# A change to a kernel

A Trainium2 kernel in raw Bass. Each change is traced through the code before it is run; then its result is given, and at the end why.

## The inputs

From the reference program:

~~~python
D_MODEL = 4096
BATCH = 1
SEQ = 256
DEPTH = 1
MEM_LEN = 256
HEAD_DIM = 128
DIL_GROUPS = ((128, 1), (512, 4), (2048, 16))
ATTN_WIDTH = 3 * D_MODEL // 8
CONV_WIDTH = 3 * D_MODEL // 8
XATTN_WIDTH = D_MODEL // 4
MIX_WIDTH = ATTN_WIDTH + CONV_WIDTH + XATTN_WIDTH
N_ATTN_HEADS = ATTN_WIDTH // HEAD_DIM
HEADS_PER_DIL = N_ATTN_HEADS // len(DIL_GROUPS)
N_XATTN_HEADS = 4
XATTN_HEAD_DIM = XATTN_WIDTH // N_XATTN_HEADS
CONV_K = 3
IN_COLS = 4 * ATTN_WIDTH + 4 * CONV_WIDTH + 2 * XATTN_WIDTH
BLOCK = 128
ROPE_THETA = 10000.0
EPS = 1e-6
NEG_INF = -1e30
kernel_name = "hybrid_dilated_conv_memory_layer"
_drawn_inputs = setup_inputs
def setup_inputs(seed: int = 0) -> dict:
    key = jax.random.key(seed)
    ks = jax.random.split(key, 10)
    f32 = jnp.float32
    x = jax.random.normal(ks[0], (BATCH, SEQ, D_MODEL), f32)
    mem = jax.random.normal(ks[1], (BATCH, MEM_LEN, D_MODEL), f32)
    pre_norm = 1.0 + 0.05 * jax.random.normal(ks[2], (DEPTH, D_MODEL), f32)
    w_in = jax.random.normal(ks[3], (DEPTH, D_MODEL, IN_COLS), f32) * D_MODEL ** -0.5
    conv_w = jax.random.normal(ks[4], (DEPTH, CONV_K, CONV_WIDTH), f32) * CONV_K ** -0.5
    mem_norm = 1.0 + 0.05 * jax.random.normal(ks[5], (DEPTH, D_MODEL), f32)
    w_mem_kv = jax.random.normal(ks[6], (DEPTH, D_MODEL, 2 * XATTN_WIDTH), f32) * D_MODEL ** -0.5
    w_out = jax.random.normal(ks[7], (DEPTH, MIX_WIDTH, D_MODEL), f32) * MIX_WIDTH ** -0.5
    post_norm = 1.0 + 0.05 * jax.random.normal(ks[8], (DEPTH, D_MODEL), f32)
    return {"x": x, "mem": mem, "pre_norm": pre_norm, "w_in": w_in, "conv_w": conv_w,
            "mem_norm": mem_norm, "w_mem_kv": w_mem_kv, "w_out": w_out,
            "post_norm": post_norm}
def setup_inputs(seed=0):
    import zlib
    import numpy as np
    out = dict(_drawn_inputs(seed))
    spreads = {}
    factors = {'mem_norm': 8.0}
    for name, (base, spread) in spreads.items():
        noise = np.random.default_rng([zlib.crc32(name.encode()), seed]).standard_normal(out[name].shape)
        drawn = base * np.exp(spread * noise) if base else spread * noise
        out[name] = __import__('jax').numpy.asarray(drawn.astype(out[name].dtype))
    for name, factor in factors.items():
        out[name] = (out[name] * factor).astype(out[name].dtype)
    return out
~~~

## The kernel

This version passes the check below. Parts that the changes do not touch are left out, as marked.

~~~python
import concourse.bass as bass
from concourse import mybir
from contextlib import ExitStack
F32 = mybir.dt.float32
F32R = mybir.dt.float32r
ALU = mybir.AluOpType
ACT = mybir.ActivationFunctionType
AX_X = mybir.AxisListType.X
P = 128
D = 4096
HALVES = 2
TOK = 256
KT = D // P
COLS = 512
RING = 4
CH = 16
MEM_CHUNKS = D // COLS
ATTN_W = CONV_W = 3 * D // 8
X_W = D // 4
HEAD = 128
XHEAD = 256
DILS = 3
HPG = COLS // HEAD
XPG = COLS // XHEAD
KEYS = P + TOK
TAPS = 3
EPS = 1e-6
SCALE = float(HEAD) ** -0.5
XSCALE = float(XHEAD) ** -0.5
LOWEST = -3.0e38
G_MEM, G_X, G_ATTN, G_CONV, G_OUT, G_END = 0, 4, 8, 20, 32, 40
COL_X = 4 * ATTN_W + 4 * CONV_W
OUT_ORDER = [(j + 12) % CH for j in range(CH)]
IN_ORDER = list(range(CH))
Y_CONV, Y_X = ATTN_W // P, (ATTN_W + CONV_W) // P
FIRST_ITEMS = [("mem", 0)]
for _m in range(1, MEM_CHUNKS):
    FIRST_ITEMS += [("mem", _m), ("w", 2 * _m - 2), ("w", 2 * _m - 1)]
FIRST_ITEMS += [("w", CH - 2), ("w", CH - 1)]
MEM_AT = [FIRST_ITEMS.index(("mem", _m)) for _m in range(MEM_CHUNKS)]
OUT_COLS = 1024
OUT_PIECES = D // OUT_COLS
PE_CUT = 8
EW_CUT = 12
V_PRE, V_MEM, V_CONV = 0, KT, 2 * KT
N_VEC = 2 * KT + TAPS * CONV_W // P
def hybrid_layer(nc, x, mem, pre_norm, w_in, conv_w, mem_norm, w_mem_kv, w_out, post_norm,
                 ident_in, rope_local, rope_q, rope_mem, masks, out):
    x_t = x.rearrange("a (h p) d -> p (a h) d", p=P)
    mem_t = mem.rearrange("a (h p) d -> p (a h) d", p=P)
    out_t = out.rearrange("a (h p) d -> p (a h) d", p=P)
    w_in_t = w_in.rearrange("a (c t p) n -> p (a c) t n", t=2, p=P)
    w_mem_t = w_mem_kv.rearrange("a (c t p) n -> p (a c) t n", t=2, p=P)
    w_out_t = w_out.rearrange("a (c t p) n -> p (a c) t n", t=2, p=P)
    with ExitStack() as ctx:
        KB = 1024
        base = -(-nc.sbuf_base // 64) * 64
        def at(name, kb, shape, dt=F32):
            return nc.alloc_sbuf_tensor_at(name, shape, dt, offset=base + int(kb * KB))
        x_hi = at("x_hi", 0, [P, KT, TOK], F32R)
        x_lo = at("x_lo", 32, [P, KT, TOK], F32R)
        y_norm = at("y_norm", 0, [P, HALVES, D])
        x_res = at("x_res", 32, [P, HALVES, D])
        y_hi = at("y_hi", 64, [P, KT, TOK], F32R)
        y_lo = at("y_lo", 96, [P, KT, TOK], F32R)
# ... lines 66 to 77 left out
        sig = at("sig", 116, [P, HALVES, COLS])
        raw = at("raw", 128, [P, RING, 2, COLS])
        w_hi = at("w_hi", 144, [P, RING, 2, COLS], F32R)
        w_lo = at("w_lo", 160, [P, RING, 2, COLS], F32R)
        mk_t = at("mk_t", 176, [P, 2 * 4, TOK])
        mv_s = at("mv_s", 184, [P, HALVES, 2, COLS])
        att = at("att", 176, [P, DILS, HALVES, COLS])
        conv_p = at("conv_p", 188, [P, HALVES, COLS])
        x_raw = at("x_raw", 192, [P, HALVES, COLS])
        conv_y = at("conv_y", 192, [P, 4, TOK])
        rot = at("rot", 196, [P, HALVES, COLS])
        b_s = at("b_s", 196, [P, HALVES, COLS])
        rot2 = at("rot2", 200, [P, COLS])
        g_post = at("g_post", 176, [P, D])
        ident = at("ident", 202, [P, P])
        vecs = at("vecs", 202.5, [P, N_VEC])
        cs_mem = at("cs_mem", 203, [P, 2, HALVES, XHEAD // 2])
        vec_rows = at("vec_rows", 205, [N_VEC, P])
        st = at("st", 207, [P, 192])
        squares = at("squares", 205, [P, HALVES, COLS], mybir.dt.bfloat16)
        mem_sq, x_sq, y_sq = (st[:, o:o + 16].rearrange("p (h c) -> p h c", h=2) for o in (0, 16, 32))
        row_sum, row_ms, row_rms = st[:, 48:50], st[:, 50:52], st[:, 52:54]
        mem_rstd, x_rstd, x_nrstd, y_rstd = (st[:, o:o + 2] for o in (54, 56, 58, 60))
# ... lines 101 to 104 left out
        acc = ctx.enter_context(nc.psum_tensor("acc", [P, 2, HALVES, COLS], F32))
        work = ctx.enter_context(nc.psum_tensor("work", [P, 4, COLS], F32))
        def sem(name):
            return ctx.enter_context(nc.semaphore(name))
        raw_landed = [sem(f"raw_landed{s}") for s in range(RING)]
        slot_seen = sem("slot_seen")
        hi_ready, lo_ready, chunks_used = sem("hi_ready"), sem("lo_ready"), sem("chunks_used")
        acc_free = [sem("acc_free0"), sem("acc_free1")]
        const_landed, mem_tab_landed, tab_landed = sem("const_landed"), sem("mem_tab_landed"), sem("tab_landed")
        mask_landed, post_landed = sem("mask_landed"), sem("post_landed")
        vecs_turned, vecs_ready = sem("vecs_turned"), sem("vecs_ready")
        x_landed, x_turned, x_hi_ready, x_lo_ready = (
            sem("x_landed"), sem("x_turned"), sem("x_hi_ready"), sem("x_lo_ready"))
        rms_step, rstd_ready = sem("rms_step"), sem("rstd_ready")
        rot_step, rot_ready, turned, turned_copied = (
            sem("rot_step"), sem("rot_ready"), sem("turned"), sem("turned_copied"))
        max_ready, sum_kept = sem("max_ready"), sem("sum_kept")
        scored, masked, neg_ready, exp_ready = sem("scored"), sem("masked"), sem("neg_ready"), sem("exp_ready")
        inv_ready = sem("inv_ready")
        probs_turned, probs_copied, mixed = sem("probs_turned"), sem("probs_copied"), sem("mixed")
        z_exp, gate_step, gated = sem("z_exp"), sem("gate_step"), sem("gated")
        fin_turned, fin_hi, fin_lo = sem("fin_turned"), sem("fin_hi"), sem("fin_lo")
        fac_min = sem("fac_min")
        fac_step, fac_exp, fac_ready, att_scaled = (
            sem("fac_step"), sem("fac_exp"), sem("fac_ready"), sem("att_scaled"))
        p_turned, tap2_ready, tap1_ready, conv_ready, y_mul = (
            sem("p_turned"), sem("tap2_ready"), sem("tap1_ready"), sem("conv_ready"), sem("y_mul"))
        tile_done = sem("tile_done")
        sq_ready, y_ready, out_ready, out_landed = (
            sem("sq_ready"), sem("y_ready"), sem("out_ready"), sem("out_landed"))
        def chunk_no(n, j):
            return n * CH + (MEM_CHUNKS + j)
        def group_done(n):
            return n * CH + (MEM_CHUNKS + CH)
        def halves_out(n, par, halves):
            return n + (2 - par + halves)
        block = ctx.enter_context(nc.Block())
        @block.sync
        def _(sp):
            for c, (kind, m) in enumerate(FIRST_ITEMS):
                if c >= RING:
                    sp.wait_ge(lo_ready, c - (RING - 1))
                source = mem_t[:, :, m * COLS:(m + 1) * COLS] if kind == "mem" else w_mem_t[:, m, :, 0:COLS]
                sp.dma_start(raw[:, c % RING], source).then_inc(raw_landed[c % RING], 16)
            def load_group(n, weights, col, order):
                for j in range(CH):
                    s = j % RING
                    sp.wait_ge(lo_ready, chunk_no(n, j) - (RING - 1))
                    sp.sem_inc(slot_seen, 1)
                    sp.dma_start(raw[:, s], weights[:, order[j], :, bass.ds(col, COLS)]
                                 ).then_inc(raw_landed[s], 16)
            for n, col in ((1, X_W), (2, COLS), (3, X_W + COLS)):
                load_group(n, w_mem_t, col, IN_ORDER)
            with sp.Fori(0, 2) as i:
                load_group(i * 2 + G_X, w_in_t, i * COLS + COL_X, IN_ORDER)
                load_group(i * 2 + (G_X + 1), w_in_t, i * COLS + (COL_X + X_W), IN_ORDER)
            with sp.Fori(0, DILS) as i:
                for part in range(4):
                    load_group(i * 4 + (G_ATTN + part), w_in_t, i * COLS + part * ATTN_W, IN_ORDER)
            with sp.Fori(0, 3) as i:
                for step, part in enumerate((0, 2, 1, 3)):
                    load_group(i * 4 + (G_CONV + step), w_in_t,
                               i * COLS + (4 * ATTN_W + part * CONV_W), IN_ORDER)
            with sp.Fori(0, 8) as i:
                load_group(i + G_OUT, w_out_t, i * COLS, OUT_ORDER)
            pieces = 0
            for h in range(HALVES):
                for q in range(OUT_PIECES):
                    pieces += 1
                    sp.wait_ge(out_ready, pieces)
                    sp.dma_start(out_t[:, h, q * OUT_COLS:(q + 1) * OUT_COLS],
                                 y_norm[:, h, q * OUT_COLS:(q + 1) * OUT_COLS]).then_inc(out_landed, 16)
            sp.wait_ge(out_landed, 16 * pieces)
        @block.gpsimd
        def _(pool_q):
            pool_q.dma_start(cs_mem[:], rope_mem).then_inc(mem_tab_landed, 16)
            for m in range(MEM_CHUNKS):
                if m > 0:
                    pool_q.wait_ge(x_lo_ready, m)
                pool_q.dma_start(x_raw[:], x_t[:, :, m * COLS:(m + 1) * COLS]).then_inc(x_landed, 16)
            pool_q.wait_ge(chunks_used, group_done(G_X - 1))
            pool_q.dma_start(cs_q[:], rope_q).then_inc(tab_landed, 16)
            pool_q.dma_start(cs_local[:], rope_local).then_inc(tab_landed, 16)
            pool_q.dma_start(mask[:], masks[0]).then_inc(mask_landed, 16)
            for g in range(1, DILS):
                pool_q.wait_ge(masked, 4 * g)
                pool_q.dma_start(mask[:], masks[g]).then_inc(mask_landed, 16)
            pool_q.wait_ge(chunks_used, group_done(G_OUT - 1))
            pool_q.dma_start(x_res[:], x_t).then_inc(post_landed, 16)
            pool_q.wait_ge(fin_lo, 16)
            pool_q.dma_start(g_post[:], post_norm.partition_broadcast(P)).then_inc(post_landed, 16)
        @block.tensor
        def _(pe):
            def turn_piece(src, banks, done):
                for t in range(4):
                    for h in range(HALVES):
                        last = nc.tensor.transpose(
                            work[:, banks[t // 2], (t % 2) * TOK + h * P:(t % 2) * TOK + (h + 1) * P],
                            src[:, h, t * P:(t + 1) * P], ident[:])
                last.then_inc(done, 1)
            def chunks(n, par, first, last, hi, lo, order=IN_ORDER):
                for j in range(first, last):
                    s = j % RING
                    if j == 0:
                        pe.wait_ge(acc_free[par], halves_out(n, par, 0))
                    if order is OUT_ORDER and j == CH - 2:
                        pe.wait_ge(fin_lo, 16)
                    product(chunk_no(n, j), s, j, order[j], par, hi, lo)
            def product(c, s, j, rows, par, hi, lo, halves=range(HALVES), used=True):
                pe.wait_ge(hi_ready, c + 1)
                pe.wait_ge(lo_ready, c + 1)
                for t in range(2):
                    k = 2 * rows + t
                    for h in halves:
                        into, tok = acc[:, par, h], slice(h * P, (h + 1) * P)
                        start, stop = j == 0 and t == 0, j == CH - 1 and t == 1
                        nc.tensor.matmul(into, hi[:, k, tok], w_hi[:, s, t], start=start, stop=False)
                        nc.tensor.matmul(into, hi[:, k, tok], w_lo[:, s, t], start=False, stop=False)
                        mm = nc.tensor.matmul(into, lo[:, k, tok], w_hi[:, s, t], start=False, stop=stop)
                if used:
                    mm.then_inc(chunks_used, 1)
                return mm
            def turn_x(m):
                pe.wait_ge(x_landed, m * 16 + 16)
                turn_piece(x_raw, (2, 3), x_turned)
            def turn_rotated(r, banks):
                pe.wait_ge(rot_ready, r * 4 + 4)
                turn_piece(rot, banks, turned)
            def turn_final(src, banks, ready, count):
                pe.wait_ge(ready, count)
                turn_piece(src, banks, fin_turned)
            pe.wait_ge(const_landed, 64)
            nc.tensor.transpose(work[:, 0, 0:N_VEC], vec_rows[:], ident[0:N_VEC, 0:N_VEC]).then_inc(vecs_turned, 1)
            pe.wait_ge(vecs_ready, 1)
            for c, (kind, m) in enumerate(FIRST_ITEMS):
                if kind == "mem":
                    pe.wait_ge(raw_landed[c % RING], 16 * (c // RING + 1))
                    if m >= 2:
                        pe.wait_ge(lo_ready, MEM_AT[m - 2] + 1)
                    turn_piece(raw[:, c % RING], (0, 1) if m % 2 == 0 else (2, 3), chunks_used)
                else:
                    product(c, c % RING, m, m, 0, y_hi, y_lo)
            chunks(1, 1, 0, 1, y_hi, y_lo)
            turn_x(0)
            chunks(1, 1, 1, 4, y_hi, y_lo)
            turn_rotated(0, (0, 1))
            chunks(1, 1, 4, 7, y_hi, y_lo)
            turn_x(1)
            chunks(1, 1, 7, 11, y_hi, y_lo)
            turn_x(2)
            chunks(1, 1, 11, CH, y_hi, y_lo)
            chunks(2, 0, 0, 1, y_hi, y_lo)
            turn_x(3)
            chunks(2, 0, 1, 6, y_hi, y_lo)
            turn_x(4)
            chunks(2, 0, 6, 11, y_hi, y_lo)
            turn_x(5)
            chunks(2, 0, 11, CH, y_hi, y_lo)
            chunks(3, 1, 0, 1, y_hi, y_lo)
            turn_x(6)
            chunks(3, 1, 1, 4, y_hi, y_lo)
            turn_rotated(1, (0, 1))
            chunks(3, 1, 4, 9, y_hi, y_lo)
            turn_x(7)
            chunks(3, 1, 9, CH, y_hi, y_lo)
            pe.wait_ge(x_lo_ready, MEM_CHUNKS)
            chunks(G_X, 0, 0, PE_CUT, x_hi, x_lo)
            with pe.Fori(0, 2) as i:
                chunks(i * 2 + G_X, 0, PE_CUT, CH, x_hi, x_lo)
                n = i * 2 + (G_X + 1)
                chunks(n, 1, 0, 4, x_hi, x_lo)
                turn_rotated(i + 2, (0, 1))
                chunks(n, 1, 4, 6, x_hi, x_lo)
                pe.wait_ge(turned_copied, i * 2 + 6)
                for hd in range(XPG):
                    for q in range(HALVES):
                        for d in range(2):
                            mm = nc.tensor.matmul(
                                work[:, 2 + hd, q * TOK:(q + 1) * TOK],
                                q_t[:, 2 * hd + d, q * P:(q + 1) * P],
                                mk_t[:, bass.ds(i * 4 + (2 * hd + d), 1), :].rearrange("p a b -> p (a b)"),
# ... lines 286 to 288 left out
                for hd in range(XPG):
                    pe.wait_ge(exp_ready, i * 4 + (2 * hd + 2))
                    for kk in range(HALVES):
                        for q in range(HALVES):
# ... lines 293 to 296 left out
                chunks(n, 1, 8, 10, x_hi, x_lo)
                pe.wait_ge(probs_copied, i * 2 + 2)
                pe.wait_ge(acc_free[1], halves_out(G_X - 1, 1, 2))
                for q in range(HALVES):
                    for hd in range(XPG):
# ... lines 302 to 314 left out
            with pe.Fori(0, DILS) as i:
# ... lines 316 to 322 left out
                chunks(n + 2, 0, 4, 6, x_hi, x_lo)
                pe.wait_ge(turned_copied, i * 4 + 12)
                for hd in range(HPG):
                    nc.tensor.matmul(work[:, hd, 0:P], q_t[:, hd, 0:P], k_t[:, hd, 0:P],
# ... lines 327 to 330 left out
                for hd in range(HPG):
                    pe.wait_ge(exp_ready, i * 8 + (2 * hd + 10))
                    nc.tensor.transpose(work[:, hd, 0:P], probs[:, hd, 0:P], ident[:])
                    for kk in range(2):
# ... lines 335 to 338 left out
                chunks(n + 3, 1, 0, 5, x_hi, x_lo)
                pe.wait_ge(probs_copied, i * 4 + 8)
                pe.wait_ge(acc_free[0], halves_out(n + 2, 0, 2))
                for hd in range(HPG):
                    nc.tensor.matmul(work[:, 0, hd * HEAD:(hd + 1) * HEAD], probs_t[:, hd, 0:P],
# ... lines 344 to 355 left out
            def convolution(i, hi, lo, order):
                n = i * 4 + G_CONV
                chunks(n, 0, PE_CUT, CH, x_hi, x_lo)
                chunks(n + 1, 1, 0, 6, x_hi, x_lo)
                pe.wait_ge(att_scaled, i * 2 + 2)
                turn_piece(att_y, (0, 1), fin_turned)
                chunks(n + 1, 1, 6, CH, x_hi, x_lo)
                chunks(n + 2, 0, 0, 4, x_hi, x_lo)
                pe.wait_ge(acc_free[1], halves_out(n + 1, 1, 2))
                turn_piece(conv_p, (0, 1), p_turned)
                chunks(n + 2, 0, 4, CH, x_hi, x_lo)
# ... lines 367 to 372 left out
            convolution(2, y_hi, y_lo, OUT_ORDER)
            with pe.Fori(0, 3) as i:
                n = i * 2 + G_OUT
                chunks(n, 0, PE_CUT, CH, y_hi, y_lo, OUT_ORDER)
                chunks(n + 1, 1, 0, CH, y_hi, y_lo, OUT_ORDER)
                chunks(n + 2, 0, 0, PE_CUT, y_hi, y_lo, OUT_ORDER)
            chunks(G_END - 2, 0, PE_CUT, CH, y_hi, y_lo, OUT_ORDER)
            last = G_END - 1
            chunks(last, 1, 0, CH - RING, y_hi, y_lo, OUT_ORDER)
            for h in range(HALVES):
                for j in range(CH - RING, CH):
                    mm = product(chunk_no(last, j), j % RING, j, OUT_ORDER[j], 1, y_hi, y_lo, halves=[h], used=False)
                mm.then_inc(tile_done, 1)
        @block.scalar
        def _(act):
            def hi(n, first, last):
                for j in range(first, last):
                    s = j % RING
                    act.wait_ge(raw_landed[s], n * (16 * CH // RING) + 16 * ((MEM_CHUNKS + j) // RING + 1))
                    act.wait_ge(chunks_used, chunk_no(n, j) - (RING - 1))
                    nc.scalar.activation(w_hi[:, s], raw[:, s], ACT.Copy).then_inc(hi_ready, 1)
            def square_piece(m, src, sq):
                for h in range(HALVES):
                    nc.scalar.activation(squares[:, h], src[:, h], ACT.Square, accum_out=sq[:, h, m:m + 1])
            def split_piece(dst_hi, banks, gain, tile, done):
                for t in range(4):
                    last = nc.scalar.activation(
                        dst_hi[:, bass.ds(tile + t, 1), :].rearrange("p a b -> p (a b)"),
                        work[:, banks[t // 2], (t % 2) * TOK:(t % 2 + 1) * TOK], ACT.Copy,
                        scale=vecs[:, bass.ds(tile + (gain + t), 1)])
                last.then_inc(done, 1)
            def split_x(m):
                act.wait_ge(x_turned, m + 1)
                square_piece(m, x_raw, x_sq)
                split_piece(x_hi, (2, 3), V_PRE, m * 4, x_hi_ready)
            def copy_turned(r, banks, dst):
                act.wait_ge(turned, r + 1)
                for b in range(2):
                    nc.scalar.activation(dst[:, 2 * b:2 * b + 2], work[:, banks[b]].rearrange("p (a b) -> p a b", a=2),
                                         ACT.Copy).then_inc(turned_copied, 1)
            def evacuate(n, par, dst, rstd):
                act.wait_ge(chunks_used, group_done(n))
                for h in range(HALVES):
                    nc.scalar.activation(dst[h], acc[:, par, h], ACT.Copy, scale=rstd[:, h:h + 1]
                                         ).then_inc(acc_free[par], 1)
            def z_exps(n, par):
                act.wait_ge(chunks_used, group_done(n))
                for h in range(HALVES):
                    nc.scalar.activation(sig[:, h], acc[:, par, h], ACT.Exp, scale=x_nrstd[:, h:h + 1]
                                         ).then_inc(z_exp, 1)
            def final_hi(f, kt, banks):
                act.wait_ge(fin_turned, f + 1)
                for b in range(2):
                    nc.scalar.activation(y_hi[:, bass.ds(kt + 2 * b, 2), :],
                                         work[:, banks[b]].rearrange("p (a b) -> p a b", a=2),
                                         ACT.Copy).then_inc(fin_hi, 1)
            act.dma_start(ident[:], ident_in).then_inc(const_landed, 16)
            for first, rows in ((V_MEM, mem_norm.rearrange("a (k p) -> (a k) p", p=P)),
                                (V_PRE, pre_norm.rearrange("a (k p) -> (a k) p", p=P)),
                                (V_CONV, conv_w.rearrange("a t (k p) -> (a t k) p", p=P))):
                act.dma_start(vec_rows[first:first + rows.shape[0], :], rows).then_inc(const_landed, 16)
            for par in range(2):
                act.sem_inc(acc_free[par], 2)
            act.wait_ge(vecs_ready, 1)
            for c, (kind, m) in enumerate(FIRST_ITEMS):
                act.wait_ge(raw_landed[c % RING], 16 * (c // RING + 1))
                if kind == "mem":
                    if m > 0:
                        act.wait_ge(hi_ready, MEM_AT[m - 1] + 1)
                    square_piece(m, raw[:, c % RING], mem_sq)
                    act.wait_ge(chunks_used, c + 1)
                    split_piece(y_hi, (0, 1) if m % 2 == 0 else (2, 3), V_MEM, 4 * m, hi_ready)
                else:
                    if c >= RING:
                        act.wait_ge(chunks_used, c - (RING - 1))
                    nc.scalar.activation(w_hi[:, c % RING], raw[:, c % RING], ACT.Copy).then_inc(hi_ready, 1)
            hi(1, 0, 1)
            act.wait_ge(rms_step, 2)
            nc.scalar.activation(row_rms, row_ms, ACT.Sqrt).then_inc(rms_step, 1)
            hi(1, 1, 6)
            split_x(0)
            hi(1, 6, 8)
# ... lines 455 to 484 left out
            with act.Fori(0, 2) as i:
# ... lines 486 to 498 left out
                for hd in range(XPG):
                    act.wait_ge(probs_turned, i * 2 + (hd + 1))
                    nc.scalar.activation(xprobs_t[:, hd], work[:, hd].rearrange("p (a b) -> p a b", a=2),
                                         ACT.Copy).then_inc(probs_copied, 1)
                hi(n + 1, 12, CH)
                hi(n + 2, 0, 4)
# ... lines 505 to 540 left out
            with act.Fori(0, 3) as i:
# ... lines 542 to 561 left out
                for b in range(2):
                    act.wait_ge(y_mul, i * 2 + (b + 1))
                    nc.scalar.activation(y_hi[:, bass.ds(i * 4 + (Y_CONV + 2 * b), 2), :],
                                         conv_y[:, 2 * b:2 * b + 2], ACT.Copy).then_inc(fin_hi, 1)
                hi(n + 4, 10, EW_CUT)
            def square_rows(n, par, g):
                act.wait_ge(chunks_used, group_done(n))
                for h in range(HALVES):
                    nc.scalar.activation(squares[:, h], acc[:, par, h], ACT.Square,
                                         accum_out=y_sq[:, h, bass.ds(g, 1)]).then_inc(sq_ready, 1)
# ... lines 572 to 592 left out
        def _(dve):
            V = nc.vector
            def lo(n, first, last):
                for j in range(first, last):
                    s = j % RING
                    dve.wait_ge(hi_ready, chunk_no(n, j) + 1)
                    V.tensor_tensor(w_lo[:, s], raw[:, s], w_hi[:, s].bitcast(F32), ALU.subtract
                                    ).then_inc(lo_ready, 1)
            def split_piece(dst_hi, dst_lo, banks, gain, tile, done):
                for t in range(4):
                    last = V.scalar_tensor_tensor(
                        dst_lo[:, bass.ds(tile + t, 1), :].rearrange("p a b -> p (a b)"),
                        work[:, banks[t // 2], (t % 2) * TOK:(t % 2 + 1) * TOK],
                        vecs[:, bass.ds(tile + (gain + t), 1)],
                        dst_hi[:, bass.ds(tile + t, 1), :].rearrange("p a b -> p (a b)").bitcast(F32),
                        ALU.mult, ALU.subtract)
                last.then_inc(done, 1)
            def split_x(m):
                dve.wait_ge(x_hi_ready, m + 1)
                split_piece(x_hi, x_lo, (2, 3), V_PRE, m * 4, x_lo_ready)
            def mean_square(sq, step, halves=slice(0, HALVES)):
                V.tensor_reduce(row_sum[:, halves], sq[:, halves], AX_X, ALU.add).then_inc(rms_step, 1)
                dve.wait_ge(rms_step, step + 1)
                V.tensor_scalar(row_ms[:, halves], row_sum[:, halves], 1.0 / D, EPS, ALU.mult, ALU.add
                                ).then_inc(rms_step, 1)
            def rstd_of(rstd, step, halves=slice(0, HALVES)):
                dve.wait_ge(rms_step, step + 3)
                V.reciprocal(rstd[:, halves], row_rms[:, halves]).then_inc(rstd_ready, 1)
            def rotate(n, par, h, rr, cs, heads, half):
                rstd = (mem_rstd if cs is cs_mem else x_rstd)[:, h:h + 1]
                a = acc[:, par, h].rearrange("p (g s d) -> p g s d", g=heads, s=2)
                o = rot[:, h].rearrange("p (g s d) -> p g s d", g=heads, s=2)
                r2 = rot2[:, :].rearrange("p (s g d) -> p s g d", s=2, g=heads)
                cos = cs[:, 0, h].unsqueeze(1).to_broadcast([P, 2 * heads, half])
                sin = cs[:, 1, h].unsqueeze(1).to_broadcast([P, heads, half])
                dve.wait_ge(chunks_used, group_done(n))
                V.scalar_tensor_tensor(rot[:, h].rearrange("p (g d) -> p g d", d=half),
                                       acc[:, par, h].rearrange("p (g d) -> p g d", d=half),
# ... lines 631 to 636 left out
                dve.wait_ge(rot_step, rr * 2 + 2)
                V.tensor_tensor(o[:, :, 0], o[:, :, 0], r2[:, 0], ALU.subtract).then_inc(rot_ready, 1)
                dve.wait_ge(acc_free[par], halves_out(n, par, h + 1))
                V.tensor_tensor(o[:, :, 1], o[:, :, 1], r2[:, 1], ALU.add).then_inc(rot_ready, 1)
            def gate_front(zi):
                for h in range(HALVES):
                    dve.wait_ge(z_exp, zi * 2 + (h + 1))
                    V.tensor_scalar(sig[:, h], sig[:, h], 1.0, None, ALU.add).then_inc(gate_step, 1)
                for h in range(HALVES):
                    dve.wait_ge(gate_step, zi * 4 + (h + 1))
                    V.reciprocal(sig[:, h], sig[:, h]).then_inc(gate_step, 1)
            def gate_back(zi, n, par):
                for h in range(HALVES):
                    dve.wait_ge(gate_step, zi * 4 + (h + 3))
                    V.scalar_tensor_tensor(sig[:, h], acc[:, par, h], x_rstd[:, h:h + 1], sig[:, h],
                                           ALU.mult, ALU.mult).then_inc(acc_free[par], 1)
            def final_lo(f, kt, banks):
                for b in range(2):
                    dve.wait_ge(fin_hi, f * 2 + (b + 1))
                    V.tensor_tensor(y_lo[:, bass.ds(kt + 2 * b, 2), :],
                                    work[:, banks[b]].rearrange("p (a b) -> p a b", a=2),
                                    y_hi[:, bass.ds(kt + 2 * b, 2), :].bitcast(F32), ALU.subtract
                                    ).then_inc(fin_lo, 1)
            dve.wait_ge(vecs_turned, 1)
            V.tensor_copy(vecs[:], work[:, 0, 0:N_VEC]).then_inc(vecs_ready, 1)
            dve.wait_ge(vecs_ready, 1)
            for c, (kind, m) in enumerate(FIRST_ITEMS):
                dve.wait_ge(hi_ready, c + 1)
                if kind == "mem":
                    split_piece(y_hi, y_lo, (0, 1) if m % 2 == 0 else (2, 3), V_MEM, 4 * m, lo_ready)
                else:
                    V.tensor_tensor(w_lo[:, c % RING], raw[:, c % RING], w_hi[:, c % RING].bitcast(F32),
                                    ALU.subtract).then_inc(lo_ready, 1)
            mean_square(mem_sq, 0)
            lo(1, 0, 3)
            rstd_of(mem_rstd, 0)
            lo(1, 3, 4)
            dve.wait_ge(mem_tab_landed, 16)
            dve.wait_ge(rstd_ready, 1)
# ... lines 676 to 747 left out
            with dve.Fori(0, DILS) as i:
# ... lines 749 to 761 left out
                for hd in range(HPG):
                    dve.wait_ge(scored, i * 4 + (hd + 5))
                    V.tensor_tensor(probs[:, hd], work[:, hd, 0:KEYS], mask[:], ALU.add).then_inc(masked, 1)
                    if hd == 1:
                        lo(n + 2, 10, 11)
# ... lines 767 to 810 left out
            def tap(i, t, k, ready):
                shift = TAPS - 1 - k
                V.scalar_tensor_tensor(conv_y[:, t, shift:TOK],
                                       work[:, t // 2, (t % 2) * TOK:(t % 2 + 1) * TOK - shift],
                                       vecs[:, bass.ds(i * 4 + (V_CONV + k * (CONV_W // P) + t), 1)],
                                       conv_y[:, t, shift:TOK], ALU.mult, ALU.add).then_inc(ready, 1)
            with dve.Fori(0, 3) as i:
# ... lines 818 to 828 left out
                lo(n + 2, 0, 4)
                dve.wait_ge(chunks_used, group_done(n + 1))
                dve.wait_ge(acc_free[0], halves_out(n, 0, 2))
                for h in range(HALVES):
# ... lines 833 to 856 left out
                for b in range(2):
                    V.tensor_tensor(conv_y[:, 2 * b:2 * b + 2], conv_y[:, 2 * b:2 * b + 2],
                                    work[:, 2 + b].rearrange("p (a b) -> p a b", a=2), ALU.mult).then_inc(y_mul, 1)
                lo(n + 4, 9, 10)
                for b in range(2):
# ... lines 862 to 866 left out
            def gain_rows(n, par, g):
                for h in range(HALVES):
                    dve.wait_ge(sq_ready, g * 2 + (h + 1))
                    V.tensor_tensor(y_norm[:, h, bass.ds(g * COLS, COLS)], acc[:, par, h],
                                    g_post[:, bass.ds(g * COLS, COLS)], ALU.mult).then_inc(acc_free[par], 1)
# ... lines 872 to 897 left out
_INS = ['x', 'mem', 'pre_norm', 'w_in', 'conv_w', 'mem_norm', 'w_mem_kv', 'w_out', 'post_norm']
def _rope_table(first, dim):
    import numpy as np
    half = dim // 2
    inv = (np.float32(1.0) / (np.float32(10000.0) ** (np.arange(half, dtype=np.float32) / np.float32(half))))
    ang = (np.arange(first, first + TOK, dtype=np.float32)[:, None] * inv[None, :].astype(np.float32))
    both = np.stack([np.cos(ang), np.sin(ang)]).astype(np.float32)
    return np.ascontiguousarray(both.reshape(2, HALVES, P, half).transpose(2, 0, 1, 3))
def _mask_table():
    import numpy as np
    out = np.empty((DILS, P, KEYS), np.float32)
    for g, (window, dil) in enumerate(((128, 1), (512, 4), (2048, 16))):
        dist = np.arange(TOK)[:, None] - np.arange(TOK)[None, :]
        seen = (dist >= 0) & (dist <= window) & (dist % dil == 0)
        full = np.where(seen, np.float32(0), np.float32(-1e30))
        out[g, :, :P] = full[:P, :P]
        out[g, :, P:] = full[P:]
    return out
def kernel(**inputs):
# ... lines 917 to 928 left out
    for name, a in [(n, inputs[n]) for n in _INS] + list(consts.items()):
        a = _np.ascontiguousarray(a)
        arrays[f"in_{name}_dram"] = a
        args.append(nc.dram_tensor(f"in_{name}_dram", a.shape, mybir.dt.from_np(a.dtype), kind="ExternalInput").ap())
    args.append(nc.dram_tensor("out_0_dram", (1, TOK, D), F32, kind="ExternalOutput").ap())
# ... lines 934 to 937 left out
~~~

## The check

Each version is built for the chip and then run in the instruction-level simulator with its race detector on. The run must end, and the outputs must be finite and agree with the reference within bounds. A version can fail by a data race, a semaphore race, a deadlock, NaN or inf, wrong values, a read of memory that it has not written, or a refusal by the build. The simulator fills memory that was never written with NaN and refuses most reads of bytes that still belong to an earlier tile.

## Change 1, to the kernel above

~~~diff
--- before.py
+++ after.py
@@ -14,7 +14,7 @@
 COLS = 512
 RING = 4
 CH = 16
-MEM_CHUNKS = D // COLS
+PIECES = D // COLS
 ATTN_W = CONV_W = 3 * D // 8
 X_W = D // 4
 HEAD = 128
@@ -33,11 +33,6 @@
 OUT_ORDER = [(j + 12) % CH for j in range(CH)]
 IN_ORDER = list(range(CH))
 Y_CONV, Y_X = ATTN_W // P, (ATTN_W + CONV_W) // P
-FIRST_ITEMS = [("mem", 0)]
-for _m in range(1, MEM_CHUNKS):
-    FIRST_ITEMS += [("mem", _m), ("w", 2 * _m - 2), ("w", 2 * _m - 1)]
-FIRST_ITEMS += [("w", CH - 2), ("w", CH - 1)]
-MEM_AT = [FIRST_ITEMS.index(("mem", _m)) for _m in range(MEM_CHUNKS)]
 OUT_COLS = 1024
 OUT_PIECES = D // OUT_COLS
 PE_CUT = 8
@@ -83,7 +78,7 @@
         mv_s = at("mv_s", 184, [P, HALVES, 2, COLS])
         att = at("att", 176, [P, DILS, HALVES, COLS])
         conv_p = at("conv_p", 188, [P, HALVES, COLS])
-        x_raw = at("x_raw", 192, [P, HALVES, COLS])
+        piece = at("piece", 188, [P, 2, HALVES, COLS])
         conv_y = at("conv_y", 192, [P, 4, TOK])
         rot = at("rot", 196, [P, HALVES, COLS])
         b_s = at("b_s", 196, [P, HALVES, COLS])
@@ -110,11 +105,13 @@
         slot_seen = sem("slot_seen")
         hi_ready, lo_ready, chunks_used = sem("hi_ready"), sem("lo_ready"), sem("chunks_used")
         acc_free = [sem("acc_free0"), sem("acc_free1")]
+        vecs_landed = sem("vecs_landed")
         const_landed, mem_tab_landed, tab_landed = sem("const_landed"), sem("mem_tab_landed"), sem("tab_landed")
         mask_landed, post_landed = sem("mask_landed"), sem("post_landed")
         vecs_turned, vecs_ready = sem("vecs_turned"), sem("vecs_ready")
-        x_landed, x_turned, x_hi_ready, x_lo_ready = (
-            sem("x_landed"), sem("x_turned"), sem("x_hi_ready"), sem("x_lo_ready"))
+        first_landed = [sem("first_landed0"), sem("first_landed1")]
+        piece_landed = [sem("piece_landed0"), sem("piece_landed1")]
+        piece_turned, piece_hi, piece_lo = sem("piece_turned"), sem("piece_hi"), sem("piece_lo")
         rms_step, rstd_ready = sem("rms_step"), sem("rstd_ready")
         rot_step, rot_ready, turned, turned_copied = (
             sem("rot_step"), sem("rot_ready"), sem("turned"), sem("turned_copied"))
@@ -133,19 +130,33 @@
         sq_ready, y_ready, out_ready, out_landed = (
             sem("sq_ready"), sem("y_ready"), sem("out_ready"), sem("out_landed"))
         def chunk_no(n, j):
-            return n * CH + (MEM_CHUNKS + j)
+            return n * CH + j
         def group_done(n):
-            return n * CH + (MEM_CHUNKS + CH)
+            return n * CH + CH
+        def piece_slot(m):
+            return 1 - m % 2 if m < PIECES else 1
+        def piece_wait(eng, m):
+            if m < 2:
+                eng.wait_ge(first_landed[m], 16)
+            else:
+                loads = m // 2 if m < PIECES else PIECES // 2 + (m - PIECES)
+                eng.wait_ge(piece_landed[piece_slot(m)], 16 * loads)
+        def piece_source(m):
+            source = mem_t if m < PIECES else x_t
+            return source[:, :, m % PIECES * COLS:(m % PIECES + 1) * COLS]
         def halves_out(n, par, halves):
             return n + (2 - par + halves)
         block = ctx.enter_context(nc.Block())
         @block.sync
         def _(sp):
-            for c, (kind, m) in enumerate(FIRST_ITEMS):
-                if c >= RING:
-                    sp.wait_ge(lo_ready, c - (RING - 1))
-                source = mem_t[:, :, m * COLS:(m + 1) * COLS] if kind == "mem" else w_mem_t[:, m, :, 0:COLS]
-                sp.dma_start(raw[:, c % RING], source).then_inc(raw_landed[c % RING], 16)
+            sp.dma_start(ident[:], ident_in).then_inc(const_landed, 16)
+            for m in range(2):
+                sp.dma_start(piece[:, piece_slot(m)], piece_source(m)).then_inc(first_landed[m], 16)
+                sp.dma_start(raw[:, m], w_mem_t[:, m, :, 0:COLS]).then_inc(raw_landed[m], 16)
+            for j in range(2, CH):
+                if j >= RING:
+                    sp.wait_ge(lo_ready, j - (RING - 1))
+                sp.dma_start(raw[:, j % RING], w_mem_t[:, j, :, 0:COLS]).then_inc(raw_landed[j % RING], 16)
             def load_group(n, weights, col, order):
                 for j in range(CH):
                     s = j % RING
@@ -178,10 +189,10 @@
         @block.gpsimd
         def _(pool_q):
             pool_q.dma_start(cs_mem[:], rope_mem).then_inc(mem_tab_landed, 16)
-            for m in range(MEM_CHUNKS):
-                if m > 0:
-                    pool_q.wait_ge(x_lo_ready, m)
-                pool_q.dma_start(x_raw[:], x_t[:, :, m * COLS:(m + 1) * COLS]).then_inc(x_landed, 16)
+            for m in range(2, 2 * PIECES):
+                pool_q.wait_ge(piece_lo, m - 1 if m <= PIECES else m)
+                s = piece_slot(m)
+                pool_q.dma_start(piece[:, s], piece_source(m)).then_inc(piece_landed[s], 16)
             pool_q.wait_ge(chunks_used, group_done(G_X - 1))
             pool_q.dma_start(cs_q[:], rope_q).then_inc(tab_landed, 16)
             pool_q.dma_start(cs_local[:], rope_local).then_inc(tab_landed, 16)
@@ -209,6 +220,8 @@
                         pe.wait_ge(acc_free[par], halves_out(n, par, 0))
                     if order is OUT_ORDER and j == CH - 2:
                         pe.wait_ge(fin_lo, 16)
+                    if n is G_MEM and j % 2 == 0:
+                        pe.wait_ge(piece_lo, j // 2 + 1)
                     product(chunk_no(n, j), s, j, order[j], par, hi, lo)
             def product(c, s, j, rows, par, hi, lo, halves=range(HALVES), used=True):
                 pe.wait_ge(hi_ready, c + 1)
@@ -224,26 +237,30 @@
                 if used:
                     mm.then_inc(chunks_used, 1)
                 return mm
+            def turn_mem(m):
+                piece_wait(pe, m)
+                if 2 <= m < PIECES:
+                    pe.wait_ge(piece_lo, m - 1)
+                elif m > PIECES:
+                    pe.wait_ge(piece_lo, m)
+                turn_piece(piece[:, piece_slot(m)], (0, 1) if m < PIECES and m % 2 == 0 else (2, 3), piece_turned)
             def turn_x(m):
-                pe.wait_ge(x_landed, m * 16 + 16)
-                turn_piece(x_raw, (2, 3), x_turned)
+                turn_mem(PIECES + m)
             def turn_rotated(r, banks):
                 pe.wait_ge(rot_ready, r * 4 + 4)
                 turn_piece(rot, banks, turned)
             def turn_final(src, banks, ready, count):
                 pe.wait_ge(ready, count)
                 turn_piece(src, banks, fin_turned)
-            pe.wait_ge(const_landed, 64)
-            nc.tensor.transpose(work[:, 0, 0:N_VEC], vec_rows[:], ident[0:N_VEC, 0:N_VEC]).then_inc(vecs_turned, 1)
+            pe.wait_ge(const_landed, 16)
+            turn_mem(0)
+            pe.wait_ge(vecs_landed, 48)
+            nc.tensor.transpose(work[:, 2, 0:N_VEC], vec_rows[:], ident[0:N_VEC, 0:N_VEC]).then_inc(vecs_turned, 1)
             pe.wait_ge(vecs_ready, 1)
-            for c, (kind, m) in enumerate(FIRST_ITEMS):
-                if kind == "mem":
-                    pe.wait_ge(raw_landed[c % RING], 16 * (c // RING + 1))
-                    if m >= 2:
-                        pe.wait_ge(lo_ready, MEM_AT[m - 2] + 1)
-                    turn_piece(raw[:, c % RING], (0, 1) if m % 2 == 0 else (2, 3), chunks_used)
-                else:
-                    product(c, c % RING, m, m, 0, y_hi, y_lo)
+            for m in range(1, PIECES):
+                turn_mem(m)
+                chunks(0, 0, 2 * m - 2, 2 * m, y_hi, y_lo)
+            chunks(0, 0, CH - 2, CH, y_hi, y_lo)
             chunks(1, 1, 0, 1, y_hi, y_lo)
             turn_x(0)
             chunks(1, 1, 1, 4, y_hi, y_lo)
@@ -267,7 +284,7 @@
             chunks(3, 1, 4, 9, y_hi, y_lo)
             turn_x(7)
             chunks(3, 1, 9, CH, y_hi, y_lo)
-            pe.wait_ge(x_lo_ready, MEM_CHUNKS)
+            pe.wait_ge(piece_lo, 2 * PIECES)
             chunks(G_X, 0, 0, PE_CUT, x_hi, x_lo)
             with pe.Fori(0, 2) as i:
                 chunks(i * 2 + G_X, 0, PE_CUT, CH, x_hi, x_lo)
@@ -388,8 +405,9 @@
             def hi(n, first, last):
                 for j in range(first, last):
                     s = j % RING
-                    act.wait_ge(raw_landed[s], n * (16 * CH // RING) + 16 * ((MEM_CHUNKS + j) // RING + 1))
-                    act.wait_ge(chunks_used, chunk_no(n, j) - (RING - 1))
+                    act.wait_ge(raw_landed[s], n * (16 * CH // RING) + 16 * (j // RING + 1))
+                    if n is not G_MEM or j >= RING:
+                        act.wait_ge(chunks_used, chunk_no(n, j) - (RING - 1))
                     nc.scalar.activation(w_hi[:, s], raw[:, s], ACT.Copy).then_inc(hi_ready, 1)
             def square_piece(m, src, sq):
                 for h in range(HALVES):
@@ -401,10 +419,18 @@
                         work[:, banks[t // 2], (t % 2) * TOK:(t % 2 + 1) * TOK], ACT.Copy,
                         scale=vecs[:, bass.ds(tile + (gain + t), 1)])
                 last.then_inc(done, 1)
+            def split_mem(m):
+                piece_wait(act, m)
+                if m > 0:
+                    act.wait_ge(piece_hi, m)
+                square_piece(m % PIECES, piece[:, piece_slot(m)], mem_sq if m < PIECES else x_sq)
+                act.wait_ge(piece_turned, m + 1)
+                if m < PIECES:
+                    split_piece(y_hi, (0, 1) if m % 2 == 0 else (2, 3), V_MEM, 4 * m, piece_hi)
+                else:
+                    split_piece(x_hi, (2, 3), V_PRE, 4 * (m - PIECES), piece_hi)
             def split_x(m):
-                act.wait_ge(x_turned, m + 1)
-                square_piece(m, x_raw, x_sq)
-                split_piece(x_hi, (2, 3), V_PRE, m * 4, x_hi_ready)
+                split_mem(PIECES + m)
             def copy_turned(r, banks, dst):
                 act.wait_ge(turned, r + 1)
                 for b in range(2):
@@ -426,26 +452,19 @@
                     nc.scalar.activation(y_hi[:, bass.ds(kt + 2 * b, 2), :],
                                          work[:, banks[b]].rearrange("p (a b) -> p a b", a=2),
                                          ACT.Copy).then_inc(fin_hi, 1)
-            act.dma_start(ident[:], ident_in).then_inc(const_landed, 16)
             for first, rows in ((V_MEM, mem_norm.rearrange("a (k p) -> (a k) p", p=P)),
                                 (V_PRE, pre_norm.rearrange("a (k p) -> (a k) p", p=P)),
                                 (V_CONV, conv_w.rearrange("a t (k p) -> (a t k) p", p=P))):
-                act.dma_start(vec_rows[first:first + rows.shape[0], :], rows).then_inc(const_landed, 16)
+                act.dma_start(vec_rows[first:first + rows.shape[0], :], rows).then_inc(vecs_landed, 16)
             for par in range(2):
                 act.sem_inc(acc_free[par], 2)
             act.wait_ge(vecs_ready, 1)
-            for c, (kind, m) in enumerate(FIRST_ITEMS):
-                act.wait_ge(raw_landed[c % RING], 16 * (c // RING + 1))
-                if kind == "mem":
-                    if m > 0:
-                        act.wait_ge(hi_ready, MEM_AT[m - 1] + 1)
-                    square_piece(m, raw[:, c % RING], mem_sq)
-                    act.wait_ge(chunks_used, c + 1)
-                    split_piece(y_hi, (0, 1) if m % 2 == 0 else (2, 3), V_MEM, 4 * m, hi_ready)
-                else:
-                    if c >= RING:
-                        act.wait_ge(chunks_used, c - (RING - 1))
-                    nc.scalar.activation(w_hi[:, c % RING], raw[:, c % RING], ACT.Copy).then_inc(hi_ready, 1)
+            split_mem(0)
+            hi(G_MEM, 0, 2)
+            for m in range(1, PIECES):
+                hi(G_MEM, 2 * m, 2 * m + 1)
+                split_mem(m)
+                hi(G_MEM, 2 * m + 1, 2 * m + 2)
             hi(1, 0, 1)
             act.wait_ge(rms_step, 2)
             nc.scalar.activation(row_rms, row_ms, ACT.Sqrt).then_inc(rms_step, 1)
@@ -607,9 +626,14 @@
                         dst_hi[:, bass.ds(tile + t, 1), :].rearrange("p a b -> p (a b)").bitcast(F32),
                         ALU.mult, ALU.subtract)
                 last.then_inc(done, 1)
+            def split_mem(m):
+                dve.wait_ge(piece_hi, m + 1)
+                if m < PIECES:
+                    split_piece(y_hi, y_lo, (0, 1) if m % 2 == 0 else (2, 3), V_MEM, 4 * m, piece_lo)
+                else:
+                    split_piece(x_hi, x_lo, (2, 3), V_PRE, 4 * (m - PIECES), piece_lo)
             def split_x(m):
-                dve.wait_ge(x_hi_ready, m + 1)
-                split_piece(x_hi, x_lo, (2, 3), V_PRE, m * 4, x_lo_ready)
+                split_mem(PIECES + m)
             def mean_square(sq, step, halves=slice(0, HALVES)):
                 V.tensor_reduce(row_sum[:, halves], sq[:, halves], AX_X, ALU.add).then_inc(rms_step, 1)
                 dve.wait_ge(rms_step, step + 1)
@@ -658,15 +682,14 @@
                                     y_hi[:, bass.ds(kt + 2 * b, 2), :].bitcast(F32), ALU.subtract
                                     ).then_inc(fin_lo, 1)
             dve.wait_ge(vecs_turned, 1)
-            V.tensor_copy(vecs[:], work[:, 0, 0:N_VEC]).then_inc(vecs_ready, 1)
+            V.tensor_copy(vecs[:], work[:, 2, 0:N_VEC]).then_inc(vecs_ready, 1)
             dve.wait_ge(vecs_ready, 1)
-            for c, (kind, m) in enumerate(FIRST_ITEMS):
-                dve.wait_ge(hi_ready, c + 1)
-                if kind == "mem":
-                    split_piece(y_hi, y_lo, (0, 1) if m % 2 == 0 else (2, 3), V_MEM, 4 * m, lo_ready)
-                else:
-                    V.tensor_tensor(w_lo[:, c % RING], raw[:, c % RING], w_hi[:, c % RING].bitcast(F32),
-                                    ALU.subtract).then_inc(lo_ready, 1)
+            split_mem(0)
+            lo(G_MEM, 0, 2)
+            for m in range(1, PIECES):
+                lo(G_MEM, 2 * m, 2 * m + 1)
+                split_mem(m)
+                lo(G_MEM, 2 * m + 1, 2 * m + 2)
             mean_square(mem_sq, 0)
             lo(1, 0, 3)
             rstd_of(mem_rstd, 0)
~~~

### Trace

1. The diff in order.
   - `MEM_CHUNKS` becomes `PIECES` (8); `FIRST_ITEMS` and `MEM_AT` go.
   - `x_raw` (192) becomes `piece` at 188, with two slots.
   - Semaphores: `x_landed`, `x_turned`, `x_hi_ready`, `x_lo_ready` go. `vecs_landed`, `first_landed` x2, `piece_landed` x2, `piece_turned`, `piece_hi` and `piece_lo` come.
   - `chunk_no` and `group_done` lose the offset of 8.
   - SP loads `ident`, pieces 0 and 1, and 16 weight chunks into `raw`. Pool loads pieces 2 to 15.
   - PE: `turn_mem`, a `piece_lo` wait in `chunks`, the vector transpose into bank 2, and group 0 through `chunks`.
   - ACT and DVE: `split_mem`, `hi`/`lo` for group 0, and `vecs` read from bank 2.

2. Space. `piece` is 2·2·512·4 = 8192 bytes, so 188 to 196 KB: slot 0 at 188 to 192, slot 1 at 192 to 196. `rot` starts at 196. `att` ends at 188 and `mk_t` at 184. `mv_s` is 184 to 192 and `conv_p` 188 to 192, so slot 0 newly overlaps both. The total does not grow.

3. Can a write of `mv_s` meet slot 0? `piece_slot(m)` is `1 - m % 2` for m < 8, then 1. Slot 0 holds pieces 1, 3, 5, 7 only. A value group (group 1 or 3) can be evacuated only after its products. Before group 1, PE runs `chunks(0, 0, CH - 2, CH, ...)`, which waits `piece_lo` >= 8. That follows `piece_hi` 8, hence ACT's square of piece 7 and PE's transposes of it. The printed `evacuate` waits `chunks_used` >= `group_done(1)` = 32. The evacuation call itself lies in left-out lines, but group 1's accumulator is not complete any sooner. `conv_p` comes much later.

4. Pool's reuse of slots, `wait_ge(piece_lo, m - 1 if m <= PIECES else m)`.
   - m=2: >=1, slot 1, last held by piece 0.
   - m=3: >=2, slot 0, piece 1.
   - m=7: >=6, slot 0, piece 5.
   - m=8: >=7, slot 1, piece 6.
   - m=9: >=9, slot 1, piece 8.
   - m=15: >=15, piece 14.

   Each `piece_lo` value implies `piece_hi`, which implies the square and `piece_turned`. Both readers of the slot are finished.

5. Landing counts. Slot 1 loads on `piece_landed[1]` are m=2, 4, 6, 8, 9...: counts 1, 2, 3, 4, 5. The formula gives 1, 2, 3, then 4+0, 4+1, and 4+7=11 for m=15; loads are 3+8=11. Slot 0: m=3, 5, 7 give 1, 2, 3. Pieces 0 and 1 have their own semaphores. Can two transfers in flight share one semaphore? The Trainium skill's DMA page warns that partial increments of a later transfer can then fill an earlier count. Here each next load of a slot follows a consumed earlier load, so only one is in flight.

6. Weight ring. Group 0 gives each slot four loads, 64 increments. `hi` waits `n*64 + 16*(j//4+1)`: j=0, n=0: 16; j=15: 64; n=1, j=0: 80, the fifth load. SP's j=4 waits `lo_ready` >= 1, j=15 waits 12, and group 1 j=0 waits 13, chunk 12's residual. Chunk numbers keep slot j%4 in every group, since 16 is a multiple of 4.
   `w_hi` reuse: j=4 waits `chunks_used` >= 1; group 1 j=0 waits 13. For j < 4 of group 0 nothing was in the slot. `w_lo` is written after `hi_ready`, which carries the same guarantee. `chunks_used` now counts products only, matching `chunk_no`.

7. PSUM banks in `work`. Piece 0 goes to banks 0, 1; the vector transpose goes to bank 2. `pe.wait_ge(vecs_ready, 1)` precedes piece 1's write to banks 2, 3. Piece 2 waits `piece_lo` >= 1, freeing banks 0, 1; piece 7 waits 6, freeing 2, 3 of piece 5. What of piece 8, which gets neither branch in `turn_mem`? It uses banks 2, 3 after piece 7. PE's previous `chunks` at j=14 waited `j // 2 + 1` = 8, which closes it. Piece 9 waits 9, piece 15 waits 15. Does ACT read a bank while DVE reads it? DVE waits `piece_hi` m+1; ACT's next read of that pair waits for a `piece_turned` that needed the relevant `piece_lo`. The rotated transposes into banks 0, 1 come after `piece_lo` 8 too.

8. Operand readiness. Chunk j reads k = 2j, 2j+1; piece j//2 covers 4(j//2) to 4(j//2)+3. The wait sits at even j and covers the odd j after it. `n is G_MEM` is true for literal 0; later groups need no piece wait because all y pieces are done. x groups wait `piece_lo` >= 16, so `x_hi` and `x_lo` are complete.

9. Start and constants. `ident` is alone on `const_landed`, 16. Three vector DMAs give `vecs_landed` 48 before the transpose. `squares` (205) overlaps `vec_rows` (205); ACT waits `vecs_ready` before `split_mem(0)`, and that follows the PE read. `vecs` is written before ACT and DVE read it.

10. `acc_free`. Group 0 now waits `halves_out(0, 0, 0)` = 2, met by ACT's `sem_inc(acc_free[par], 2)`, issued before ACT waits for anything. Later increments need group 0 done, so no other increment can meet this wait.

11. Deadlock, by hand.
   - Start: PE turns piece 0 with no need of ACT, then the vectors; DVE copies them; ACT and DVE split 0; ACT `hi` 0, 1, 2; PE turns 1; ACT splits 1 and does `hi` 3. PE chunk 0 needs `piece_lo` 1 and `lo_ready` 1, both there.
   - m=2: ACT's `hi` 4 needs `chunks_used` 1, which PE gives before turning piece 2. Piece 2's load needs `piece_lo` 1.
   - m=4: `hi` 8 needs 5; PE runs chunk 4 after turning piece 3, and needs `piece_lo` 3, given in the m=2 trip.
   - m=7: `hi` 14 needs 11; chunk 10 needs `piece_lo` 6 and `hi` 10, both from the trip m=5. Piece 7 needs `piece_lo` 6 for load and banks. `hi` 15 needs 12.
   - Tail: `hi(1, 0, 1)` needs 13, from PE's chunk 12 before the `piece_lo` 8 wait.
   - Piece 8 is loaded on `piece_lo` 7, so `turn_x(0)` proceeds. ACT's `hi(1, 1, 6)` needs at most 18, met by group 1's chunks 0 and 1, the second after `turn_x(0)`, which does not need ACT.

12. Statistics. ACT now squares before `piece_turned`, but after its own `piece_wait` and `piece_hi` >= m, so `squares` is not rewritten early. Column m % 8 of `mem_sq` or `x_sq` is right. DVE has waited `piece_hi` 8 before `mean_square(mem_sq, 0)`; ACT's queue is strict FIFO, so the earlier accumulators precede it.

13. Legality and names. GpSimd still only issues DMAs. Transposes read SBUF and write PSUM. Eight semaphores replace four. Printed uses of removed names are all replaced; left-out lines are outside the hunks and remain unseen.

14. Weighing. No fault was found. The riskiest access is piece 8's transpose into banks 2, 3 without its own bank wait, closed by `pe.wait_ge(piece_lo, j // 2 + 1)` at j=14. Next is slot 0 under `mv_s`, closed by the same wait. The forecast is a pass.

Verdict before the run: it passes the check (chance of passing: 90 in 100).

### Result

The version passed the check.

## Why change 1 passed

A near version failed with a data race:

~~~text
RaceCondition: Single-core race (core 0)
WRITE(mv_s_72) without proper synchronization with prior op WRITE(piece_75) that updates piece_landed0 to 96, but this WRITE only waited on piece_landed0 >= 80. The prior op is SDMA packets on SWDGE queue 0 (qPoolDynamic) engines 0,1,2,3,4,5,6,7,8,9,10,11,12,13,14,15 (#11 on engine 0).
Prior Instruction I-1950 :  PL DMACopy wait:S[piece_lo]>=11 out=[dt.float32@piece_75_set:[[2048, 128], [512, 2], [1, 512]]] in=[dt.float32@in_x_dram_set+2048:[[4096, 128], [524288, 2], [1, 512]]] queue=qPoolDynamic mode=Copy oob_is_err=True cce_op=AluOpType.bypass single_packet=False ant_dge_precooked=False  update:S[piece_landed0]+=16
[cut]
~~~

From that version to this one (the hunks that bear on the fault; 3 others are left out):

~~~diff
--- before.py
+++ after.py
@@ -134,9 +134,12 @@
         def group_done(n):
             return n * CH + CH
+        def piece_slot(m):
+            return 1 - m % 2 if m < PIECES else 1
         def piece_wait(eng, m):
             if m < 2:
                 eng.wait_ge(first_landed[m], 16)
             else:
-                eng.wait_ge(piece_landed[m % 2], 16 * (m // 2))
+                loads = m // 2 if m < PIECES else PIECES // 2 + (m - PIECES)
+                eng.wait_ge(piece_landed[piece_slot(m)], 16 * loads)
         def piece_source(m):
             source = mem_t if m < PIECES else x_t
@@ -188,6 +191,7 @@
             pool_q.dma_start(cs_mem[:], rope_mem).then_inc(mem_tab_landed, 16)
             for m in range(2, 2 * PIECES):
-                pool_q.wait_ge(piece_lo, m - 1)
-                pool_q.dma_start(piece[:, m % 2], piece_source(m)).then_inc(piece_landed[m % 2], 16)
+                pool_q.wait_ge(piece_lo, m - 1 if m <= PIECES else m)
+                s = piece_slot(m)
+                pool_q.dma_start(piece[:, s], piece_source(m)).then_inc(piece_landed[s], 16)
             pool_q.wait_ge(chunks_used, group_done(G_X - 1))
             pool_q.dma_start(cs_q[:], rope_q).then_inc(tab_landed, 16)
~~~

The easiest place to break is the new overlap in SBUF. `piece` starts at 188 KB, so its slot 0 covers 188 to 192 KB, the upper half of `mv_s` (184 to 192 KB). Group 1 is a value group, and its result goes into `mv_s` while x pieces are still streaming in.

The line `return 1 - m % 2 if m < PIECES else 1` keeps slot 0 for memory pieces 1, 3, 5 and 7. The wait `pe.wait_ge(piece_lo, j // 2 + 1)` at j=14 asks for 8, so all four are consumed before group 1 begins. Every x piece, 8 to 15, uses slot 1 at 192 to 196 KB.

The near version used `piece[:, m % 2]`, which put pieces 8, 10, 12 and 14 in slot 0. Its message names I-1950, waiting for `piece_lo` >= 11. That is m=12, whose load raises `piece_landed0` to 16·6 = 96. The write of `mv_s` was ordered only behind 80, the load of piece 10. In this version the last slot 0 load raises `piece_landed0` to 48.

The rule comes from the message: a write must be ordered after an earlier DMA write of the same bytes. The evacuating instruction is in left-out lines; group 1's value evacuation is the likely one.

The trace in hindsight. The forecast was right. Step 3 decided it: slot 0 holds only pieces 1, 3, 5 and 7, and PE's wait for `piece_lo` >= 8 comes before group 1. Steps 4 and 5 support it with the slot map and the load counts, 3 in slot 0 and 11 in slot 1. The weighing puts piece 8's PSUM banks first and slot 0 second; the near run shows slot 0 was where a neighbouring version broke. Step 3 rested on an evacuation call in left-out lines, and step 13 left unseen uses of removed names open; the pass settles both for the simulator. Steps 4 and 12 lean on ScalarE's in-order queue for squares without their own increment; a chip run is not run.

To carry over. When a staging buffer grows over another tensor's bytes, list for each slot the last load that uses it, and check that this load and its readers are ordered before the other tensor's first write.
